# A change to a kernel

A Trainium2 kernel in Tile for eight cores. Each change is traced through the code before it is run; then its result is given, and at the end why.

## The inputs

From the reference program:

~~~python
D_MODEL = 1024
BATCH = 1
SEQ = 1024
DEPTH = 1
GRID_W = 64
CTX_LEN = 256
SSD_HEADS = 16
SSD_HEAD_DIM = 64
SSD_INNER = SSD_HEADS * SSD_HEAD_DIM
SSD_GROUPS = 2
SSD_STATE = 128
SSD_CONV = 5
SSD_CHUNK = 128
SSD_XBC = SSD_INNER + 2 * SSD_GROUPS * SSD_STATE
SSD_COLS = SSD_XBC + 2 * SSD_HEADS
FFT_GROUPS = 4
FFT_GROUP_DIM = 128
FFT_WIDTH = FFT_GROUPS * FFT_GROUP_DIM
GMLP_GROUPS = 4
GMLP_GROUP_DIM = 128
GMLP_WIDTH = GMLP_GROUPS * GMLP_GROUP_DIM
GMLP_CHUNK = 128
N_BRANCH = 3
D_FF = 2816
FFN_CONV = 3
EPS = 1e-6
OFF_DT = SSD_XBC
OFF_Z = SSD_COLS
OFF_FFT = OFF_Z + SSD_INNER
OFF_GMLP = OFF_FFT + FFT_WIDTH
OFF_GATE = OFF_GMLP + 2 * GMLP_WIDTH
IN_COLS = OFF_GATE + N_BRANCH * D_MODEL
IN_SPLIT = (OFF_DT, OFF_Z, OFF_FFT, OFF_GMLP, OFF_GATE)
kernel_name = "hybrid_ssd_fnet_gmlp_convffn_dit"
_first_inputs = setup_float32
_narrow_inputs = setup_float32
~~~

The reference program's inputs, by name, type and shape, before any split over the cores:

~~~text
x: bfloat16 [1, 1024, 1024]
c: bfloat16 [1, 1024]
ctx: bfloat16 [1, 256, 1024]
c_ctx: bfloat16 [1024]
w_mod: bfloat16 [1, 1024, 6144]
b_mod: bfloat16 [1, 6144]
norm1_w: bfloat16 [1, 1024]
w_in: bfloat16 [1, 1024, 7200]
ssd_conv_w: bfloat16 [1, 5, 1536]
ssd_conv_b: bfloat16 [1, 1536]
ssd_a_log: bfloat16 [1, 2, 16]
ssd_dt_bias: bfloat16 [1, 2, 16]
ssd_d: bfloat16 [1, 16]
ssd_norm_w: bfloat16 [1, 1024]
gmlp_w_s: bfloat16 [1, 4, 128, 128]
gmlp_b_s: bfloat16 [1, 4, 128]
w_ssd_o: bfloat16 [1, 1024, 1024]
w_fft_o: bfloat16 [1, 512, 1024]
w_gmlp_o: bfloat16 [1, 512, 1024]
w_out: bfloat16 [1, 1024, 1024]
norm2_w: bfloat16 [1, 1024]
ffn_w_up: bfloat16 [1, 1024, 5632]
ffn_conv_w: bfloat16 [1, 3, 5632]
ffn_conv_b: bfloat16 [1, 5632]
ffn_w_down: bfloat16 [1, 2816, 1024]
final_norm_w: bfloat16 [1024]
~~~

## The kernel

This version passes the check below. Parts that the changes do not touch are left out, as marked.

~~~python
import math
import numpy as np
import ml_dtypes
from concourse import mybir
import concourse.bass as bass
AF = mybir.ActivationFunctionType
OP = mybir.AluOpType
BF = mybir.dt.bfloat16
F32 = mybir.dt.float32
EPS = 1e-6
RG = [list(range(8))]
def input_shard_spec():
# ... lines 13 to 16 left out
def _consts():
    i = np.arange(128)
    k, q = i[:, None], i[None, :]
    ident = (k == q)
    cst = np.concatenate([ident, k <= q, k >= q, np.ones((128, 128)), k > q, k < q], axis=1)
    ang = 2 * np.pi * np.outer(i, i) / 128.0
    s = 1.0 / math.sqrt(128.0)
    dft = np.stack([np.concatenate([np.cos(ang[:, 64 * h:64 * h + 64]), np.sin(ang[:, 64 * h:64 * h + 64])], axis=1)
# ... lines 25 to 29 left out
        a = 2 * np.pi * ((l[:, :, None] * (2 * kk + par)[None, None, :]) % 1024) / 1024.0
        seq[:, :, par, 0, :] = np.cos(a).transpose(1, 0, 2) / 32.0
        seq[:, :, par, 1, :] = -np.sin(a).transpose(1, 0, 2) / 32.0
    b = ml_dtypes.bfloat16
    return cst.astype(np.float32).astype(b), dft.astype(b), seq.reshape(128, 8192).astype(b)
def kernel(tc, ins, outs):
    nc = tc.nc
    V, A, G, T, SY = nc.vector, nc.scalar, nc.gpsimd, nc.tensor, nc.sync
    DEP = mybir.DependencyInfo(mybir.DependencyClass.Sync, mybir.DependencyReason.DATA)
    def gate(load, after):
        if after is not None:
            tc.add_manual_dep(load.ins, after.ins.name, DEP, reason="pace")
        return load
    cst_np, dft_np, seq_np = _consts()
    cst_d = nc.inline_tensor(cst_np, name="cst_tab")
    dft_d = nc.inline_tensor(dft_np, name="dft_tab")
    seq_d = nc.inline_tensor(seq_np, name="seq_tab")
    pid = SY.partition_id()
    pida = A.partition_id()
    def mm(out, lhsT, rhs, start, stop):
        return T.matmul(out, lhsT, rhs, start=start, stop=stop)
    with tc.sbuf_pool(name="P", bufs=1) as P, tc.psum_pool(name="PS", bufs=8) as PP:
        def ps(shape, dt=F32):
            return PP.tile(shape, dt, tag="ps", name="ps")
        w_in = ins["w_in"][0].rearrange("(k p) c -> p k c", p=128)
        cst = P.tile([128, 6, 128], BF, name="cst")
# ... lines 56 to 65 stand in the diff
        fnwb = P.tile([128, 1024], BF, name="fnwb")
        ident = cst[:, 0, :]
        mh = P.tile([128, 2], F32, name="mh")
        V.memset(mh[:], -0.5)
        def rsq(ap):
            G.tensor_tensor(ap, ap, mh[:ap.shape[0], 0:ap.shape[1]], OP.pow)
        WA = P.tile([128, 8, 1024], BF, tag="WA", name="wssd")
# ... lines 73 to 127 stand in the diff
        sm1 = S.tile([128, 16, 2], F32, name="sm1")
        pm = ps([128, 4])
        for t in range(2):
            for k in range(8):
                mm(pm[:, 2 * t:2 * t + 2], wmod1[:, k, t * 128:(t + 1) * 128], sc[:, k, :], k == 0, k == 7)
        V.tensor_copy(sm1i[:], pm[:])
        with tc.collective(replica_groups=RG, shared_outs=[sm1[:]], sems=1) as cc:
# ... lines 135 to 141 stand in the diff
            A.activation(sq[:n, :], src[:n, :], AF.Square, accum_out=ss[:n, :])
            V.tensor_scalar(ss[:n, :], ss[:n, :], 1.0 / 1024, EPS, OP.mult, OP.add)
# ... lines 144 to 180 stand in the diff
            T.transpose(pf[:, k, :], w_f[:, k, :], ident)
        A.copy(w_fT[:], pf[:])
        for h in range(2):
            pw = ps([128, 4, 128])
            for k in range(4):
                mm(pw[:, k, :], w_fT[:, 4 * h + k, :], dftc[:], True, True)
            A.copy(w_tok[:, 4 * h:4 * h + 4, 256:384], pw[:])
        gate(SY.dma_start(out=w_tok[:, :, 384:768], in_=w_in[:, :, bass.ds(4128 + pid * 384, 384)]), last_mod)
        gate(SY.dma_start(out=wmod2[:], in_=wm[:, :, bass.ds(2048 + pid * 512, 512)]), last_mod)
        seqA = [P.tile([128, 2, 2, 2, 512], BF, tag="K20a%d" % h, name="seq%d" % h) for h in range(2)]
        for h in range(2):
            SY.dma_start(out=seqA[h][:], in_=seq_d[:, 4096 * h:4096 * h + 4096].rearrange(
                "p (c a b k) -> p c a b k", c=2, a=2, b=2))
        wsr = S.tile([128, 128], BF, name="wsr")
        gate(SY.dma_start(out=wsr[:], in_=ins["gmlp_w_s"][0][bass.ds(g4, 1), :, :].rearrange("a q s -> (a q) s")), last_mod)
# ... lines 196 to 204 stand in the diff
        pdt = ps([128, 10, 4])
# ... lines 206 to 228 stand in the diff
        eal = S.tile([128, 4], F32, name="eal")
        A.activation(eal[:], hcf[:, 4:8], AF.Exp)
        dtv = S.tile([128, 10, 4], F32, name="dtv")
        V.tensor_tensor(dtv[:], pdt[:], hcf[:, 0:4].unsqueeze(1).to_broadcast([128, 10, 4]), OP.add)
        dte = S.tile([128, 10, 4], F32, name="dte")
        A.activation(dte[:], dtv[:], AF.Abs)
        A.activation(dte[:], dte[:], AF.Exp, scale=-1.0)
        A.activation(dte[:], dte[:], AF.Ln, bias=1.0)
        dt = S.tile([128, 10, 4], F32, name="dt")
        V.scalar_tensor_tensor(dt[:], dtv[:], 0.0, dte[:], OP.max, OP.add)
        la = S.tile([128, 10, 4], F32, name="la")
        V.scalar_tensor_tensor(la[:], dt[:], -1.0, eal[:].unsqueeze(1).to_broadcast([128, 10, 4]), OP.mult, OP.mult)
        lhl = S.tile([128, 2, 40], BF, name="lhl")
        laf = la[:].rearrange("p c j -> p (c j)")
        V.tensor_copy(lhl[:, 0, :], laf)
        V.tensor_tensor(lhl[:, 1, :], laf, lhl[:, 0, :], OP.subtract)
        pcum = ps([128, 5, 40])
        for kd in range(5):
            for b in range(2):
                mm(pcum[:, kd, :], cst[:, kd + 1, :], lhl[:, b, :], b == 0, b == 1)
        E = S.tile([128, 5, 10, 4], F32, name="E")
        A.activation(E[:].rearrange("p a c j -> p a (c j)"), pcum[:], AF.Exp)
        Ein = S.tile([128, 8, 4], F32, name="Ein")
        V.tensor_copy(Ein[:, :, 0:2], E[:, 0, 0:8, 0:2])
        V.tensor_copy(Ein[:, :, 2:4], E[:, 1, 0:8, 2:4])
        idD = S.tile([128, 2, 128], BF, name="idD")
        for h in range(2):
            V.tensor_scalar(idD[:, h, :], ident, hcf[:, 8 + h:9 + h], None, OP.mult)
        sm2i = S.tile([128, 8], F32, name="sm2i")
        sm2 = S.tile([128, 32, 2], F32, name="sm2")
        pm2 = ps([128, 8])
        for t in range(4):
            for k in range(8):
                mm(pm2[:, 2 * t:2 * t + 2], wmod2[:, k, t * 128:(t + 1) * 128], sc[:, k, :], k == 0, k == 7)
        V.tensor_copy(sm2i[:], pm2[:])
        with tc.collective(replica_groups=RG, shared_outs=[sm2[:]], sems=1) as cc:
            inc = cc.remote_dma_broadcast_einops(sm2[:].rearrange("p (r t) v -> p r (t v)", r=8), sm2i[:],
# ... lines 266 to 272 stand in the diff
            for h in range(2):
                gb = S.tile([128, 4, 128], BF, tag="gb", name="gb", bufs=2)
                G.tensor_copy(gb[:], mod2[:, t0 + 4 * h:t0 + 4 * h + 4].unsqueeze(2).to_broadcast([128, 4, 128]))
# ... lines 276 to 282 stand in the diff
            V.tensor_copy(fcp[:, 2 * i:2 * i + 2, :], pfr[:].rearrange("p (a b) -> p a b", a=2))
        sz = S.tile([128, 8, 128], BF, tag="xn128", name="sz")
        uv = S.tile([128, 8, 128], BF, tag="xn32", name="uv")
        Pt = S.tile([128, 8, 128], BF, tag="sq", name="Pt")
        tokmm = []
        for c in range(8):
            pa = ps([128, 384])
            for k in range(8):
                i = mm(pa[:], hlT[:, k, c * 128:(c + 1) * 128], w_tok[:, k, 0:384], k == 0, k == 7)
            tokmm.append(i)
            tz = S.tile([128, 2, 128], F32, tag="tz", name="tz", bufs=2)
# ... lines 294 to 302 stand in the diff
        x_tok = S.tile([128, 10, 128], BF, tag="raw", bufs=2, name="x_tok")
        B_tok = S.tile([128, 10, 128], BF, tag="raw", bufs=2, name="B_tok")
        for src, dst in ((xT, x_tok), (BT, B_tok)):
            for (c0, n) in ((0, 8), (8, 2)):
                pt = ps([128, 8, 128], BF)
# ... lines 308 to 321 stand in the diff
            for q in range(2):
                c = 2 * c2 + q
                mm(pst[:, q, :], B_tok[:, c, :], xw[:, c, :, :].rearrange("p a e -> p (a e)"), True, True)
            A.copy(st[:, 2 * c2:2 * c2 + 2, :, :].rearrange("p c a e -> p c (a e)"), pst[:])
        prev = P.tile([128, 8, 4, 64], BF, tag="K4", name="prev")
        for d, eng, order in ((0, V, [8, 9] + list(range(8))), (1, G, [9, 8] + list(range(7, -1, -1)))):
            cur = None
            for n, c in enumerate(order):
                if c < 8:
                    A.copy(prev[:, c, 2 * d:2 * d + 2, :], cur[:])
                if n == 9:
                    break
                nxt = S.tile([128, 2, 64], F32, tag="S%d" % d, name="Sst", bufs=2)
                if n == 0:
                    eng.tensor_copy(nxt[:], st[:, c, 2 * d:2 * d + 2, :])
                elif d == 0:
                    for h in range(2):
                        eng.scalar_tensor_tensor(nxt[:, h, :], cur[:, h, :], E[:, 2, c, 2 * d + h:2 * d + h + 1],
                                                 st[:, c, 2 * d + h, :], OP.mult, OP.add)
                else:
# ... lines 342 to 353 stand in the diff
            L = S.tile([128, 2, 2, 128], BF, tag="L", name="L", bufs=3)
            A.activation(L[:].rearrange("p d h q -> p d (h q)"), pd[:], AF.Exp)
            pcb = ps([128, 128])
            o = off(c)
            mm(pcb[:], BT[:, o:o + 128], CT[:, o:o + 128], True, True)
            cbm = S.tile([128, 2, 128], BF, tag="cbm", name="cbm", bufs=2)
            V.tensor_tensor(cbm[:], pcb[:].unsqueeze(1).to_broadcast([128, 2, 128]), cst[:, 1:3, :], OP.mult)
            for h in range(2):
                V.tensor_tensor(L[:, :, h, :], L[:, :, h, :], cbm[:], OP.mult)
            py = ps([128, 384])
            for h in range(2):
                yh = py[:, 64 * h:64 * h + 64]
                mm(yh, idD[:, h, :], x_tok[:, c, 64 * h:64 * h + 64], True, False)
                for d in range(2):
                    mm(yh, L[:, d, h, :], xdt[:, c, 2 * d + h, :], False, d == 1)
            mm(py[:, 128:384], CT[:, o:o + 128], prev[:, c, :, :].rearrange("p a e -> p (a e)"), True, True)
            yo = S.tile([128, 4, 64], F32, tag="yo", name="yo", bufs=2)
            V.tensor_tensor(yo[:], py[:, 128:384].rearrange("p (a e) -> p a e", a=4),
                            Ein[:, c, :].unsqueeze(2).to_broadcast([128, 4, 64]), OP.mult)
# ... lines 373 to 379 stand in the diff
        T.transpose(pws[:], wsr[:], ident)
        A.mul(wsT[:], pws[:], 0.25)
        bs = S.tile([128, 1], F32, name="bs")
        V.tensor_scalar(bs[:], prm[:, BS:BS + 1], 0.5, None, OP.mult)
        psg = ps([128, 8, 64])
        mm(psg[:], wsT[:], uv[:, :, 64:128], True, True)
        V.scalar_tensor_tensor(fgsend[1][:], psg[:], bs[:], uv[:, :, 0:64], OP.add, OP.mult)
        Pf = S.tile([128, 2, 4, 128], BF, tag="w_fT", name="Pf")
        V.tensor_tensor(Pf[:, 0, :, :], Pt[:, 0:4, :], Pt[:, 4:8, :], OP.add)
        V.tensor_tensor(Pf[:, 1, :, :], Pt[:, 0:4, :], Pt[:, 4:8, :], OP.subtract)
        yfT = S.tile([64, 512, 2], BF, name="yfT")
        for par in range(2):
            pfy = ps([64, 512])
            n = 0
            for c in range(4):
                for b in range(2):
                    mm(pfy[:], Pf[:, par, c, 64 * b:64 * b + 64], seqA[c // 2][:, c % 2, par, b, :], n == 0, n == 7)
                    n += 1
            A.copy(yfT[:, :, par], pfy[:])
        ptf = ps([128, 8, 64], BF)
        yfv = yfT[:].rearrange("p a b -> p (a b)")
        for c in range(8):
            T.transpose(ptf[:, c, :], yfv[:, c * 128:(c + 1) * 128], ident[:64, :64])
        V.tensor_copy(fgsend[0][:], ptf[:])
        with tc.collective(replica_groups=RG, shared_outs=[f[:] for f in fgrecv], sems=2) as cc:
            for h in (1, 0):
                inc = cc.remote_dma_broadcast_einops(fgrecv[h][:], fgsend[h][:].rearrange("p s f -> p (s f)"),
# ... lines 407 to 413 stand in the diff
            for k in range(8):
                i = mm(pg[:], hlT[:, k, c * 128:(c + 1) * 128], w_tok[:, k, 384:768], k == 0, k == 7)
            gmm.append(i)
            A.activation(gsend[:, c, :], pg[:], AF.Tanh, scale=0.5)
        with tc.collective(replica_groups=RG, shared_outs=[grecv[:]], sems=1) as cc:
# ... lines 419 to 428 stand in the diff
            gate(SY.dma_start(out=WB[:, 4 * h:4 * h + 4, :], in_=wv(("w_fft_o", "w_gmlp_o")[h])), tokmm[1 + h])
# ... lines 430 to 436 stand in the diff
            wup[i] = view
            for s in range(2):
                gate(SY.dma_start(out=view[:, :, s, :], in_=wu[:, :, s, i, :]), after)
        for n, (tag, cnt) in enumerate((("K20a0", 1), ("K20a1", 1), ("K20b", 2), ("K12b", 1), ("K10", 1))):
            t = P.tile([128, cnt, 8, 2, 256], BF, tag=tag, name="wupk%d" % n)
            for q in range(cnt):
                i = [0, 1, 2, 4, 5][n] + q
                load_up(i, t[:, q], None)
# ... lines 445 to 460 stand in the diff
                    p12 = ps([128, 512])
                    for t in range(4):
                        mm(p12[:], fT[:, 4 * b + t, :], WB[:, 4 * b + t, h * 512:(h + 1) * 512], t == 0, t == 3)
                    V.scalar_tensor_tensor((ab, tb)[b][:, h, :], gfl[:, (1 + b) * 1024 + h * 512:(1 + b) * 1024 + h * 512 + 512],
                                           1.0, p12[:], OP.add, OP.mult)
# ... lines 466 to 485 stand in the diff
                p0 = ps([128, 512])
                for t in range(8):
                    mm(p0[:], yT[:, t, :], WA[:, t, h * 512:(h + 1) * 512], t == 0, t == 7)
                V.scalar_tensor_tensor(tb[:, h, :], gfl[:, h * 512:(h + 1) * 512], 1.0, p0[:], OP.add, OP.mult)
                V.tensor_tensor(m[:, h * 512:(h + 1) * 512], tb[:, h, :], ab[:, h, :], OP.add)
# ... lines 491 to 497 stand in the diff
            for h in range(2):
                hs = slice(h * 512, (h + 1) * 512)
# ... lines 500 to 507 stand in the diff
            V.tensor_scalar(r2[:], r2[:], 1.0 / 1024, EPS, OP.mult, OP.add)
            rsq(r2[:])
# ... lines 510 to 522 stand in the diff
                t = P.tile([128, 8, 1024], BF, tag=tag, name="wdn%d" % n)
                for q in range(0, cnt, 2):
                    SY.dma_start(out=t[:, q:q + 2, :], in_=wd[:, i0 + q:i0 + q + 2, :])
# ... lines 526 to 532 stand in the diff
                        for k in range(8):
                            mm(pu[:, s, q, :], wup[i2][:, k, s, q * 128:(q + 1) * 128], h2T[:, k, :], k == 0, k == 7)
                ca = M.tile([128, 2, 2, 128], F32, tag="ca", name="ca", bufs=3)
                for s in range(2):
                    for q in range(2):
                        ti = s * 22 + 2 * i2 + q
                        A.activation(ca[:, s, q, :], pu[:, s, q, :], AF.Identity, bias=fcp[:, 3, ti:ti + 1],
                                     scale=fcp[:, 1, ti:ti + 1])
                        cr = ca[:, s, q, :].rearrange("p (r t) -> p r t", r=2)
                        pr = pu[:, s, q, :].rearrange("p (r t) -> p r t", r=2)
                        V.scalar_tensor_tensor(cr[:, :, 1:64], pr[:, :, 0:63], fcp[:, 0, ti:ti + 1], cr[:, :, 1:64],
                                               OP.mult, OP.add)
                        V.scalar_tensor_tensor(cr[:, :, 0:63], pr[:, :, 1:64], fcp[:, 2, ti:ti + 1], cr[:, :, 0:63],
                                               OP.mult, OP.add)
# ... lines 547 to 556 stand in the diff
                V.tensor_tensor(tb[:, h, :], pdn[h][:], g12b[:, 1, hs], OP.mult)
                V.tensor_tensor(xr[:, hs], xr[:, hs], tb[:, h, :], OP.add)
                A.activation(x2sq[:, hs], xr[:, hs], AF.Square, accum_out=s3[:, h:h + 1])
# ... lines 560 to 566 stand in the diff
                V.scalar_tensor_tensor(fo[:, hs], xr[:, hs], r2[:], fnwb[:, hs], OP.mult, OP.mult)
            with tc.collective(replica_groups=RG, shared_outs=[f[:] for f in fin], sems=2) as cc:
                for h in range(2):
                    inc = cc.remote_dma_broadcast_einops(fin[h][:], fo[:, h * 512:(h + 1) * 512],
                                                         remote_sem=cc.sems[h], repeat="R p f -> S p R f")
                for h in range(2):
                    cc.wait_inc(cc.sems[h], inc, acquire=[fin[h][:]])
            ov = outs[0][0].rearrange("(r p) f -> p r f", r=8)
            for h in range(2):
                SY.dma_start(out=ov[:, :, h * 512:(h + 1) * 512], in_=fin[h][:])
~~~

## The check

Each version is built for the chip and then run in the instruction-level simulator with its race detector on. The run must end, and the outputs must be finite and agree with the reference within bounds. A version can fail by a data race, a semaphore race, a deadlock, NaN or inf, wrong values, a read of memory that it has not written, or a refusal by the build. The simulator fills memory that was never written with NaN and refuses most reads of bytes that still belong to an earlier tile. Tile gives a tile its slot at its first write; tiles of one tag take their slots in the order in which the code first writes them, while other ready work may be reordered; a deadlock over slots is found when the kernel is built.

## Change 1, to the kernel above

~~~diff
--- before.py
+++ after.py
@@ -56,10 +56,12 @@
         x_own = P.tile([128, 1024], BF, name="x_own")
         grecv = P.tile([128, 8, 384], BF, name="grecv")
         fgrecv = [P.tile([128, 8, 64], BF, name="fgrecv%d" % h) for h in range(2)]
-        yrecv = P.tile([128, 8, 128], BF, name="yrecv")
-        prm = P.tile([128, 96], F32, name="prm")
+        yrecv = P.tile([128, 8, 130], BF, name="yrecv")
+        prmA = P.tile([128, 56], F32, name="prmA")
+        prm = P.tile([128, 40], F32, name="prm")
         fcp = P.tile([128, 4, 44], F32, name="fcp")
-        gsn = P.tile([128, 4], F32, name="gsn")
+        own = P.tile([128, 8, 160], BF, tag="own", name="own")
+        ab = P.tile([128, 2, 512], F32, name="ab")
         A2 = P.tile([128, 8], F32, name="A2")
         SH2 = P.tile([128, 8], F32, name="SH2")
         g12b = P.tile([128, 2, 1024], BF, name="g12b")
@@ -73,55 +75,51 @@
         WB = P.tile([128, 8, 1024], BF, tag="WB", name="wfg")
         WC = P.tile([128, 8, 1024], BF, tag="WC", name="wout")
         hlT = P.tile([128, 8, 1280], BF, tag="K20b", name="hlT")
-        ev = [P.tile([128, 8, 4, 160], BF, tag="K20a%d" % h, name="ev%d" % h) for h in range(2)]
+        ev = [P.tile([128, 2, 8, 2, 160], BF, tag="K20a%d" % h, name="ev%d" % h) for h in range(2)]
         wmod1 = P.tile([128, 8, 256], BF, tag="K4", name="wmod1")
         wmod2 = P.tile([128, 8, 512], BF, tag="K10", name="wmod2")
         w_tok = P.tile([128, 8, 768], BF, tag="K12b", name="w_tok")
         S_ctx = tc.sbuf_pool(name="S", bufs=1)
         S = S_ctx.__enter__()
+        pre = S.tile([128, 1], F32, name="pre")
+        A.activation(pre[:], mh[:, 0:1], AF.Silu)
+        grp = pid // 4
+        g4 = pid // 2
+        offs = [pid * 128, 1024 + grp * 128, 1280 + grp * 128]
         cv = S.tile([128, 2, 8], BF, name="cv")
         A.dma_start(out=cv[:, 0, :], in_=ins["c"][0].rearrange("(p k) -> p k", p=128))
         A.dma_start(out=cv[:, 1, :], in_=ins["c_ctx"].rearrange("(p k) -> p k", p=128))
+        cstr = cst_d[:, :].rearrange("p (a b) -> p a b", a=6)
+        A.dma_start(out=cst[:, 0, :], in_=cstr[:, 0, :])
+        prowA = S.tile([56, 128], BF, name="prowA")
+        A.dma_start(out=prowA[0:8, :], in_=ins["norm1_w"][0].rearrange("(a b) -> a b", b=128))
+        A.dma_start(out=prowA[8:56, :], in_=ins["b_mod"][0].rearrange("(a b) -> a b", b=128))
         wm = ins["w_mod"][0].rearrange("(p k) c -> p k c", p=128)
         SY.dma_start(out=x_own[:], in_=ins["x"][0])
-        c_own = S.tile([32, 1024], BF, tag="c_own", name="c_own")
+        c_own = P.tile([32, 1024], BF, tag="c_own", name="c_own")
         SY.dma_start(out=c_own[:], in_=ins["ctx"][0])
-        SY.dma_start(out=cst[:], in_=cst_d[:, :].rearrange("p (a b) -> p a b", a=6))
         SY.dma_start(out=wmod1[:], in_=wm[:, :, bass.ds(pid * 256, 256)])
-        prow = S.tile([96, 128], BF, name="prow")
-        V.memset(prow[:], 0.0)
-        A.dma_start(out=prow[0:8, :], in_=ins["norm1_w"][0].rearrange("(a b) -> a b", b=128))
-        A.dma_start(out=prow[8:16, :], in_=ins["norm2_w"][0].rearrange("(a b) -> a b", b=128))
-        A.dma_start(out=prow[16:64, :], in_=ins["b_mod"][0].rearrange("(a b) -> a b", b=128))
-        A.dma_start(out=prow[64:72, :], in_=ins["ssd_norm_w"][0].rearrange("(a b) -> a b", b=128))
-        grp = pid // 4
-        g4 = pid // 2
+        w_xbc = P.tile([128, 8, 3, 128], BF, tag="wx", name="w_xbc")
+        SY.dma_start(out=w_xbc[:, :, 2, :], in_=w_in[:, :, bass.ds(offs[2], 128)])
+        w_dt = S.tile([128, 8, 2, 2], BF, name="w_dt")
+        for d in range(2):
+            SY.dma_start(out=w_dt[:, :, d, :], in_=w_in[:, :, bass.ds(1536 + 16 * d + pid * 2, 2)])
+        prow = S.tile([40, 128], BF, name="prow")
+        SY.dma_start(out=cst[:, 1:6, :], in_=cstr[:, 1:6, :])
+        SY.dma_start(out=prow[0:8, :], in_=ins["norm2_w"][0].rearrange("(a b) -> a b", b=128))
+        SY.dma_start(out=prow[8:16, :], in_=ins["ssd_norm_w"][0].rearrange("(a b) -> a b", b=128))
         cw = ins["ssd_conv_w"][0]
         cbv = ins["ssd_conv_b"]
-        offs = [pid * 128, 1024 + grp * 128, 1280 + grp * 128]
-        for j in range(3):
-            SY.dma_start(out=prow[72 + 5 * j:77 + 5 * j, :], in_=cw[:, bass.ds(offs[j], 128)])
-            SY.dma_start(out=prow[87 + j:88 + j, :], in_=cbv[:, bass.ds(offs[j], 128)])
-        SY.dma_start(out=prow[90:91, :], in_=ins["gmlp_b_s"][0][bass.ds(g4, 1), :])
+        for j in (2, 0, 1):
+            SY.dma_start(out=prow[16 + 5 * j:21 + 5 * j, :], in_=cw[:, bass.ds(offs[j], 128)])
+            SY.dma_start(out=prow[31 + j:32 + j, :], in_=cbv[:, bass.ds(offs[j], 128)])
+        SY.dma_start(out=prow[34:35, :], in_=ins["gmlp_b_s"][0][bass.ds(g4, 1), :])
         hc = S.tile([128, 10], BF, name="hc")
         SY.dma_start(out=hc[:, 0:4].rearrange("p (a b) -> p a b", a=2),
                      in_=ins["ssd_dt_bias"][0][:, bass.ds(pid * 2, 2)].partition_broadcast(128))
         SY.dma_start(out=hc[:, 4:8].rearrange("p (a b) -> p a b", a=2),
                      in_=ins["ssd_a_log"][0][:, bass.ds(pid * 2, 2)].partition_broadcast(128))
         SY.dma_start(out=hc[:, 8:10], in_=ins["ssd_d"][0][bass.ds(pid * 2, 2)].partition_broadcast(128))
-        w_xbc = S.tile([128, 8, 3, 128], BF, tag="wx", name="w_xbc")
-        for j in range(3):
-            SY.dma_start(out=w_xbc[:, :, j, :], in_=w_in[:, :, bass.ds(offs[j], 128)])
-        w_dt = S.tile([128, 8, 2, 2], BF, name="w_dt")
-        for d in range(2):
-            SY.dma_start(out=w_dt[:, :, d, :], in_=w_in[:, :, bass.ds(1536 + 16 * d + pid * 2, 2)])
-        w_f = S.tile([128, 8, 128], BF, tag="acc", name="w_f")
-        SY.dma_start(out=w_f[:], in_=w_in[:, :, bass.ds(2592 + g4 * 128, 128)])
-        dftc = S.tile([128, 128], BF, name="dftc")
-        SY.dma_start(out=dftc[:], in_=dft_d[bass.ds(pid, 1), :, :].rearrange("a p c -> (a p) c"))
-        SY.dma_start(out=w_tok[:, :, 0:128], in_=w_in[:, :, bass.ds(1568 + pid * 128, 128)])
-        SY.dma_start(out=w_tok[:, :, 128:192], in_=w_in[:, :, bass.ds(3104 + pid * 64, 64)])
-        SY.dma_start(out=w_tok[:, :, 192:256], in_=w_in[:, :, bass.ds(3616 + pid * 64, 64)])
         sc = S.tile([128, 8, 2], BF, name="silc")
         A.activation(sc[:].rearrange("p k v -> p v k"), cv[:], AF.Silu)
         sm1i = S.tile([128, 4], F32, name="sm1i")
@@ -135,7 +133,6 @@
             inc = cc.remote_dma_broadcast_einops(sm1[:].rearrange("p (r t) v -> p r (t v)", r=8), sm1i[:],
                                                  remote_sem=cc.sems[0], repeat="R p f -> S p R f")
             cc.wait_inc(cc.sems[0], inc, acquire=[sm1[:]])
-        own = S.tile([128, 8, 160], BF, name="own")
         for src, n, o in ((x_own, 128, 0), (c_own, 32, 128)):
             sq = S.tile([128, 1024], BF, tag="sq", name="sq")
             ss = S.tile([128, 1], F32, tag="ss%d" % n, name="ss")
@@ -144,37 +141,64 @@
             rsq(ss[:n, :])
             xn = S.tile([128, 1024], BF, tag="xn%d" % n, name="xn")
             V.tensor_scalar(xn[:n, :], src[:n, :], ss[:n, :], None, OP.mult)
-            pt = ps([128, 8, 128], BF)
-            for k in range(8):
-                T.transpose(pt[:, k, 0:n], xn[:n, k * 128:(k + 1) * 128], ident[:n, :n])
-            if n == 128:
-                V.tensor_copy(own[:, :, o:o + n], pt[:, :, 0:n])
-            else:
-                A.copy(own[:, :, o:o + n], pt[:, :, 0:n])
-        with tc.collective(replica_groups=RG, shared_outs=[e[:] for e in ev], sems=2) as cc:
-            for h in range(2):
+            for h in range(2):
+                pt = ps([128, 4, 128], BF)
+                for k in range(4):
+                    T.transpose(pt[:, k, 0:n], xn[:n, (4 * h + k) * 128:(4 * h + k + 1) * 128], ident[:n, :n])
+                if n == 128 and h == 0:
+                    V.tensor_copy(own[:, 4 * h:4 * h + 4, o:o + n], pt[:, :, 0:n])
+                else:
+                    A.copy(own[:, 4 * h:4 * h + 4, o:o + n], pt[:, :, 0:n])
+        with tc.collective(replica_groups=RG, shared_outs=[e[:] for e in ev], sems=4) as cc:
+            for h in range(4):
                 inc = cc.remote_dma_broadcast_einops(
-                    ev[h][:].rearrange("p r k t -> p r (k t)"),
-                    own[:, 4 * h:4 * h + 4, :].rearrange("p k t -> p (k t)"),
+                    ev[h // 2][:, h % 2].rearrange("p r k t -> p r (k t)"),
+                    own[:, 2 * h:2 * h + 2, :].rearrange("p k t -> p (k t)"),
                     remote_sem=cc.sems[h], repeat="R p f -> S p R f")
-            for h in range(2):
-                cc.wait_inc(cc.sems[h], inc, acquire=[ev[h][:]])
-        ptp = ps([128, 96], BF)
-        T.transpose(ptp[:], prow[:], ident[:96, :96])
-        V.tensor_copy(prm[:], ptp[:])
-        NW1, NW2, BM, SNW, CW, CB, BS = 0, 8, 16, 64, 72, 87, 90
+            for h in range(4):
+                cc.wait_inc(cc.sems[h], inc, acquire=[ev[h // 2][:, h % 2]])
+        ownf = own[:].rearrange("p k t -> p (k t)")
+        warm = ps([128, 512])
+        for i in range(22):
+            mm(warm[:], own[:, 0, 0:128], ownf[:, 0:512], True, True)
+        ptp = ps([128, 56], BF)
+        T.transpose(ptp[:], prowA[:], ident[:56, :56])
+        V.tensor_copy(prmA[:], ptp[:])
+        NW1, BM = 0, 8
         mod1 = S.tile([128, 16, 2], F32, name="mod1")
-        V.tensor_tensor(mod1[:], sm1[:], prm[:, BM:BM + 16].unsqueeze(2).to_broadcast([128, 16, 2]), OP.add)
+        V.tensor_tensor(mod1[:], sm1[:], prmA[:, BM:BM + 16].unsqueeze(2).to_broadcast([128, 16, 2]), OP.add)
         A1 = S.tile([128, 8, 2], F32, name="A1")
         V.scalar_tensor_tensor(A1[:], mod1[:, 8:16, :], 1.0,
-                               prm[:, NW1:NW1 + 8].unsqueeze(2).to_broadcast([128, 8, 2]), OP.add, OP.mult)
-        last_mod = None
+                               prmA[:, NW1:NW1 + 8].unsqueeze(2).to_broadcast([128, 8, 2]), OP.add, OP.mult)
+        first_mod = None
         for k in range(8):
-            e = ev[k // 4]
-            last_mod = V.tensor_scalar(hlT[:, k, 0:1024].rearrange("p (r t) -> p r t", r=8), e[:, :, k % 4, 0:128],
-                                       A1[:, k, 0:1], mod1[:, k, 0:1], OP.mult, OP.add)
-            V.tensor_scalar(hlT[:, k, 1024:1280].rearrange("p (r t) -> p r t", r=8), e[:, :, k % 4, 128:160],
+            e = ev[k // 4][:, (k // 2) % 2]
+            lat_o = hlT[:, k, 0:1024].rearrange("p (r t) -> p r t", r=8)
+            if k % 4 == 3:
+                A.activation(lat_o, e[:, :, k % 2, 0:128], AF.Identity, bias=mod1[:, k, 0:1], scale=A1[:, k, 0:1])
+            else:
+                i = V.tensor_scalar(lat_o, e[:, :, k % 2, 0:128], A1[:, k, 0:1], mod1[:, k, 0:1], OP.mult, OP.add)
+                first_mod = first_mod or i
+            G.tensor_scalar(hlT[:, k, 1024:1280].rearrange("p (r t) -> p r t", r=8), e[:, :, k % 2, 128:160],
                             A1[:, k, 1:2], mod1[:, k, 1:2], OP.mult, OP.add)
+        ptp2 = ps([128, 40], BF)
+        T.transpose(ptp2[:, 0:35], prow[0:35, :], ident[:35, :35])
+        V.tensor_copy(prm[:, 0:35], ptp2[:, 0:35])
+        NW2, SNW, CW, CB, BS = 0, 8, 16, 31, 34
+        dg = S.tile([128, 2, 5, 128], BF, name="dg")
+        for j in range(2):
+            for t in range(5):
+                (V if t < 3 else G).tensor_scalar(dg[:, j, t, :], ident, prm[:, CW + 5 * j + t:CW + 5 * j + t + 1], None, OP.mult)
+        last_mod = first_mod
+        for j in (0, 1):
+            gate(SY.dma_start(out=w_xbc[:, :, j, :], in_=w_in[:, :, bass.ds(offs[j], 128)]), first_mod)
+        w_f = S.tile([128, 8, 128], BF, tag="acc", name="w_f")
+        gate(SY.dma_start(out=w_f[:], in_=w_in[:, :, bass.ds(2592 + g4 * 128, 128)]), first_mod)
+        dftc = S.tile([128, 128], BF, name="dftc")
+        gate(SY.dma_start(out=dftc[:], in_=dft_d[bass.ds(pid, 1), :, :].rearrange("a p c -> (a p) c")), first_mod)
+        gate(SY.dma_start(out=w_tok[:, :, 0:128], in_=w_in[:, :, bass.ds(1568 + pid * 128, 128)]), first_mod)
+        gate(SY.dma_start(out=w_tok[:, :, 128:192], in_=w_in[:, :, bass.ds(3104 + pid * 64, 64)]), first_mod)
+        gate(SY.dma_start(out=w_tok[:, :, 192:256], in_=w_in[:, :, bass.ds(3616 + pid * 64, 64)]), first_mod)
         w_fT = S.tile([128, 8, 128], BF, tag="w_fT", name="w_fT")
         pf = ps([128, 8, 128], BF)
         for k in range(8):
@@ -196,9 +220,9 @@
         frow = [S.tile([88, 128], BF, name="frow%d" % i) for i in range(2)]
         fw = ins["ffn_conv_w"][0].rearrange("j (a b) -> j a b", b=128)
         for j in range(3):
-            gate(A.dma_start(out=frow[j // 2][44 * (j % 2):44 * (j % 2) + 44, :], in_=fw[j]), last_mod)
-        gate(A.dma_start(out=frow[1][44:88, :], in_=ins["ffn_conv_b"][0].rearrange("(a b) -> a b", b=128)), last_mod)
-        gate(A.dma_start(out=fnwb[:], in_=ins["final_norm_w"][:].partition_broadcast(128)), last_mod)
+            gate(SY.dma_start(out=frow[j // 2][44 * (j % 2):44 * (j % 2) + 44, :], in_=fw[j]), last_mod)
+        gate(SY.dma_start(out=frow[1][44:88, :], in_=ins["ffn_conv_b"][0].rearrange("(a b) -> a b", b=128)), last_mod)
+        gate(SY.dma_start(out=fnwb[:], in_=ins["final_norm_w"][:].partition_broadcast(128)), last_mod)
         cT = [S.tile([128, 1284], BF, name="cT%d" % j) for j in range(3)]
         def off(c):
             return c * 128 if c < 8 else 1028 + (c - 8) * 128
@@ -206,23 +230,33 @@
         for c in range(10):
             for k in range(8):
                 mm(pdt[:, c, :], hlT[:, k, c * 128:(c + 1) * 128], w_dt[:, k, :, :].rearrange("p a b -> p (a b)"), k == 0, k == 7)
-        for j in range(3):
+        for j in (2, 0, 1):
             raw = S.tile([128, 1288], BF, tag="raw", name="raw", bufs=2)
             V.memset(raw[:, 0:2], 0.0)
             V.memset(raw[:, 1026:1030], 0.0)
             V.memset(raw[:, 1286:1288], 0.0)
-            for (t0, n, o) in ((0, 512, 2), (512, 512, 514), (1024, 256, 1030)):
+            for n3, (t0, n, o) in enumerate(((0, 512, 2), (512, 512, 514), (1024, 256, 1030))):
                 pr = ps([128, 512])
                 for k in range(8):
                     mm(pr[:, :n], w_xbc[:, k, j, :], hlT[:, k, t0:t0 + n], k == 0, k == 7)
-                A.copy(raw[:, o:o + n], pr[:, :n])
-            acc = S.tile([128, 1284], F32, tag="acc", name="acc")
-            V.tensor_scalar(acc[:], raw[:, 0:1284], prm[:, CW + 5 * j:CW + 5 * j + 1], prm[:, CB + j:CB + j + 1],
-                            OP.mult, OP.add)
-            for t in range(1, 5):
-                V.scalar_tensor_tensor(acc[:], raw[:, t:t + 1284], prm[:, CW + 5 * j + t:CW + 5 * j + t + 1], acc[:],
-                                       OP.mult, OP.add)
-            A.activation(cT[j][:], acc[:], AF.Silu)
+                if n3 == 0:
+                    V.tensor_copy(raw[:, o:o + n], pr[:, :n])
+                else:
+                    A.copy(raw[:, o:o + n], pr[:, :n])
+            cb = prm[:, CB + j:CB + j + 1]
+            if j == 2:
+                acc = S.tile([128, 1284], F32, tag="acc", name="acc")
+                V.tensor_scalar(acc[:], raw[:, 0:1284], prm[:, CW + 5 * j:CW + 5 * j + 1], cb, OP.mult, OP.add)
+                for t in range(1, 5):
+                    V.scalar_tensor_tensor(acc[:], raw[:, t:t + 1284], prm[:, CW + 5 * j + t:CW + 5 * j + t + 1], acc[:],
+                                           OP.mult, OP.add)
+                A.activation(cT[j][:], acc[:], AF.Silu)
+            else:
+                for (t0, n) in ((0, 512), (512, 512), (1028, 256)):
+                    pc = ps([128, 512])
+                    for t in range(5):
+                        mm(pc[:, :n], dg[:, j, t, :], raw[:, t0 + t:t0 + t + n], t == 0, t == 4)
+                    A.activation(cT[j][:, t0:t0 + n], pc[:, :n], AF.Silu, bias=cb)
         xT, BT, CT = cT
         hcf = S.tile([128, 10], F32, name="hcf")
         V.tensor_copy(hcf[:], hc[:])
@@ -266,7 +300,7 @@
                                                  remote_sem=cc.sems[0], repeat="R p f -> S p R f")
             cc.wait_inc(cc.sems[0], inc, acquire=[sm2[:]])
         mod2 = S.tile([128, 32], F32, name="mod2")
-        V.tensor_tensor(mod2[:], sm2[:, :, 0], prm[:, BM + 16:BM + 48], OP.add)
+        V.tensor_tensor(mod2[:], sm2[:, :, 0], prmA[:, BM + 16:BM + 48], OP.add)
         V.scalar_tensor_tensor(A2[:], mod2[:, 16:24], 1.0, prm[:, NW2:NW2 + 8], OP.add, OP.mult)
         V.tensor_copy(SH2[:], mod2[:, 8:16])
         for gi, t0 in ((0, 0), (1, 24)):
@@ -276,7 +310,7 @@
                 pg = ps([128, 4, 128])
                 for k in range(4):
                     mm(pg[:, k, :], gb[:, k, :], ident, True, True)
-                A.copy(g12b[:, gi, h * 512:(h + 1) * 512], pg[:].rearrange("p a b -> p (a b)"))
+                A.mul(g12b[:, gi, h * 512:(h + 1) * 512], pg[:].rearrange("p a b -> p (a b)"), (0.5, 1.0)[gi])
         for i in range(2):
             pfr = ps([128, 88], BF)
             T.transpose(pfr[:], frow[i][:], ident[:88, :88])
@@ -294,9 +328,8 @@
             x2 = S.tile([128, 128], F32, tag="x2", name="x2", bufs=2)
             A.copy(Pt[:, c, :], pa[:, 256:384])
             A.activation(tz[:, 0, :], pa[:, 0:128], AF.Tanh, scale=0.5)
-            A.activation(x2[:], pa[:, 128:256], AF.Square)
-            V.tensor_scalar(x2[:], x2[:], 0.044715, 1.0, OP.mult, OP.add)
-            V.tensor_tensor(x2[:], x2[:], pa[:, 128:256], OP.mult)
+            A.activation(x2[:], pa[:, 128:256], AF.Square, scale=math.sqrt(0.044715))
+            V.scalar_tensor_tensor(x2[:], x2[:], 1.0, pa[:, 128:256], OP.add, OP.mult)
             A.activation(tz[:, 1, :], x2[:], AF.Tanh, scale=math.sqrt(2 / math.pi))
             V.scalar_tensor_tensor(sz[:, c, :], tz[:, 0, :], 1.0, pa[:, 0:128], OP.add, OP.mult)
             V.scalar_tensor_tensor(uv[:, c, :], tz[:, 1, :], 1.0, pa[:, 128:256], OP.add, OP.mult)
@@ -308,14 +341,18 @@
                 for c in range(n):
                     T.transpose(pt[:, c, :], src[:, off(c0 + c):off(c0 + c) + 128], ident)
                 V.tensor_copy(dst[:, c0:c0 + n, :], pt[:, 0:n, :])
-        xdt = P.tile([128, 10, 4, 64], BF, tag="K10", name="xdt")
+        xdt = P.tile([128, 8, 4, 64], BF, tag="K10", name="xdt")
         xw = S.tile([128, 10, 4, 64], BF, name="xw")
+        wE = S.tile([128, 10, 4], F32, name="wE")
         for d in range(2):
-            o4 = xdt[:, :, 2 * d:2 * d + 2, :]
-            V.tensor_tensor(o4, x_tok[:].rearrange("p c (h e) -> p c h e", h=2),
-                            dt[:, :, 2 * d:2 * d + 2].unsqueeze(3).to_broadcast([128, 10, 2, 64]), OP.mult)
-            V.tensor_tensor(xw[:, :, 2 * d:2 * d + 2, :], o4,
-                            E[:, 3 + d, :, 2 * d:2 * d + 2].unsqueeze(3).to_broadcast([128, 10, 2, 64]), OP.mult)
+            V.tensor_tensor(wE[:, :, 2 * d:2 * d + 2], E[:, 3 + d, :, 2 * d:2 * d + 2], dt[:, :, 2 * d:2 * d + 2], OP.mult)
+        xt4 = x_tok[:].rearrange("p c (h e) -> p c h e", h=2)
+        for d in range(2):
+            V.tensor_tensor(xw[:, :, 2 * d:2 * d + 2, :], xt4,
+                            wE[:, :, 2 * d:2 * d + 2].unsqueeze(3).to_broadcast([128, 10, 2, 64]), OP.mult)
+        for d in range(2):
+            G.tensor_tensor(xdt[:, :, 2 * d:2 * d + 2, :], xt4[:, 0:8],
+                            dt[:, 0:8, 2 * d:2 * d + 2].unsqueeze(3).to_broadcast([128, 8, 2, 64]), OP.mult)
         st = S.tile([128, 10, 4, 64], BF, tag="acc", name="st")
         for c2 in range(5):
             pst = ps([128, 2, 256])
@@ -342,12 +379,13 @@
                     eng.tensor_tensor(nxt[:], cur[:], E[:, 2, c, 2 * d:2 * d + 2].unsqueeze(2).to_broadcast([128, 2, 64]), OP.mult)
                     eng.tensor_tensor(nxt[:], nxt[:], st[:, c, 2 * d:2 * d + 2, :], OP.add)
                 cur = nxt
-        ysend = S.tile([128, 8, 128], BF, tag="c_own", name="ysend")
+        ysend = P.tile([128, 8, 130], BF, tag="c_own", name="ysend")
+        yssq = S.tile([128, 8], F32, name="yssq")
         for c in range(8):
             R = S.tile([128, 2, 2, 128], BF, tag="R", name="R", bufs=3)
             for d in range(2):
                 for h in range(2):
-                    V.tensor_scalar(R[:, d, h, :], cst[:, 1 + d, :], la[:, c, 2 * d + h:2 * d + h + 1], None, OP.mult)
+                    G.tensor_scalar(R[:, d, h, :], cst[:, 1 + d, :], la[:, c, 2 * d + h:2 * d + h + 1], None, OP.mult)
             pd = ps([128, 2, 256])
             for d in range(2):
                 mm(pd[:, d, :], cst[:, 4 + d, :], R[:, d, :, :].rearrange("p h q -> p (h q)"), True, True)
@@ -373,7 +411,13 @@
             yy = S.tile([128, 128], F32, tag="yy", name="yy", bufs=2)
             V.tensor_tensor(yy[:], yo[:, 0:2, :].rearrange("p a e -> p (a e)"), yo[:, 2:4, :].rearrange("p a e -> p (a e)"), OP.add)
             V.tensor_tensor(yy[:], yy[:], py[:, 0:128], OP.add)
-            V.tensor_tensor(ysend[:, c, :], yy[:], sz[:, c, :], OP.mult)
+            V.tensor_tensor(ysend[:, c, 0:128], yy[:], sz[:, c, :], OP.mult)
+            A.activation(yy[:], ysend[:, c, 0:128], AF.Square, accum_out=yssq[:, c:c + 1])
+        V.tensor_copy(ysend[:].rearrange("p c f -> p (c f)").bitcast(F32).rearrange("p (c f) -> p c f", c=8)[:, :, 64], yssq[:])
+        with tc.collective(replica_groups=RG, shared_outs=[yrecv[:]], sems=1) as cc:
+            inc = cc.remote_dma_broadcast_einops(yrecv[:], ysend[:].rearrange("p s f -> p (s f)"),
+                                                 remote_sem=cc.sems[0], rearrange="R p (S f) -> S p R f")
+            cc.wait_inc(cc.sems[0], inc, acquire=[yrecv[:]])
         fgsend = [S.tile([128, 8, 64], BF, name="fgsend%d" % h) for h in range(2)]
         wsT = S.tile([128, 128], BF, name="wsT")
         pws = ps([128, 128], BF)
@@ -407,7 +451,7 @@
                                                      remote_sem=cc.sems[h], rearrange="R p (S f) -> S p R f")
             for h in (1, 0):
                 cc.wait_inc(cc.sems[h], inc, acquire=[fgrecv[h][:]])
-        gsend = S.tile([128, 8, 384], BF, tag="wx", name="gsend")
+        gsend = P.tile([128, 8, 384], BF, tag="wx", name="gsend")
         gmm = []
         for c in range(8):
             pg = ps([128, 384])
@@ -419,10 +463,6 @@
             inc = cc.remote_dma_broadcast_einops(grecv[:], gsend[:].rearrange("p s f -> p (s f)"),
                                                  remote_sem=cc.sems[0], rearrange="R p (S f) -> S p R f")
             cc.wait_inc(cc.sems[0], inc, acquire=[grecv[:]])
-        with tc.collective(replica_groups=RG, shared_outs=[yrecv[:]], sems=1) as cc:
-            inc = cc.remote_dma_broadcast_einops(yrecv[:], ysend[:].rearrange("p s f -> p (s f)"),
-                                                 remote_sem=cc.sems[0], rearrange="R p (S f) -> S p R f")
-            cc.wait_inc(cc.sems[0], inc, acquire=[yrecv[:]])
         def wv(name, p=128):
             return ins[name][0].rearrange("(k p) c -> p k c", p=p)
         for h in range(2):
@@ -430,7 +470,9 @@
         for h in range(2):
             gate(SY.dma_start(out=WA[:, 4 * h:4 * h + 4, :], in_=wv("w_ssd_o")[:, 4 * h:4 * h + 4, :]), tokmm[4 + h])
         for h in range(2):
-            gate(SY.dma_start(out=WC[:, 4 * h:4 * h + 4, :], in_=wv("w_out")[:, 4 * h:4 * h + 4, :]), gmm[h])
+            gate(SY.dma_start(out=WC[:, 4 * h:4 * h + 4, :], in_=wv("w_out")[:, 4 * h:4 * h + 4, :]), tokmm[6 + h])
+        for k in range(8):
+            G.tensor_tensor(WC[:, k, :], WC[:, k, :], g12b[:, 0, :], OP.mult)
         wu = ins["ffn_w_up"][0].rearrange("(k p) (s i c) -> p k s i c", p=128, s=2, c=256)
         wup = [None] * 11
         def load_up(i, view, after):
@@ -445,16 +487,15 @@
         S_ctx.__exit__(None, None, None)
         with tc.sbuf_pool(name="M", bufs=1, reuse_waits="tile") as M:
             for i in range(6, 11):
-                t = M.tile([128, 8, 2, 256], BF, tag="wm", bufs=4, name="wupm%d" % i)
+                t = M.tile([128, 8, 2, 256], BF, tag="wm", bufs=3, name="wupm%d" % i)
                 load_up(i, t[:], None)
-            fT = M.tile([128, 8, 128], BF, name="fT")
+            fT = P.tile([128, 8, 128], BF, tag="own", name="fT")
             ptm = ps([128, 8, 128], BF)
             for h in range(2):
                 for t in range(4):
                     T.transpose(ptm[:, 4 * h + t, :], fgrecv[h][:, 2 * t:2 * t + 2, :].rearrange("p a b -> p (a b)"), ident)
             V.tensor_copy(fT[:], ptm[:])
             gfl = grecv[:].rearrange("p r f -> p (r f)")
-            ab = M.tile([128, 2, 512], F32, name="ab")
             tb = M.tile([128, 2, 512], F32, name="tb")
             for h in range(2):
                 for b in range(2):
@@ -466,20 +507,20 @@
                 G.tensor_tensor(ab[:, h, :], ab[:, h, :], tb[:, h, :], OP.add)
             yss = M.tile([128, 2], F32, name="yss")
             yn = M.tile([128, 1024], BF, tag="yn", name="yn")
-            yfl = yrecv[:].rearrange("p r f -> p (r f)")
-            for g in range(2):
-                A.activation(yn[:, g * 512:(g + 1) * 512], yfl[:, g * 512:(g + 1) * 512], AF.Square,
-                             accum_out=yss[:, g:g + 1])
+            yfb = yrecv[:].rearrange("p r f -> p (r f)").bitcast(F32).rearrange("p (g r f) -> p g r f", g=2, r=4)
+            V.reduce_sum(yss[:], yfb[:, :, :, 64], axis=mybir.AxisListType.X)
             V.tensor_scalar(yss[:], yss[:], 1.0 / 2048, EPS, OP.mult, OP.add)
             rsq(yss[:])
             for g in range(2):
-                V.tensor_scalar(yn[:, g * 512:(g + 1) * 512], yfl[:, g * 512:(g + 1) * 512], yss[:, g:g + 1], 0.5,
-                                OP.mult, OP.mult)
+                V.tensor_scalar(yn[:, g * 512:(g + 1) * 512].rearrange("p (r f) -> p r f", r=4),
+                                yrecv[:, 4 * g:4 * g + 4, 0:128], yss[:, g:g + 1], 0.5, OP.mult, OP.mult)
             yT = M.tile([128, 8, 128], BF, name="yT")
-            pty = ps([128, 8, 128], BF)
-            for t in range(8):
-                T.transpose(pty[:, t, :], yn[:, t * 128:(t + 1) * 128], ident)
-            V.tensor_tensor(yT[:], pty[:], prm[:, SNW:SNW + 8].unsqueeze(2).to_broadcast([128, 8, 128]), OP.mult)
+            for g in range(2):
+                pty = ps([128, 4, 128], BF)
+                for t in range(4):
+                    T.transpose(pty[:, t, :], yn[:, (4 * g + t) * 128:(4 * g + t + 1) * 128], ident)
+                V.tensor_tensor(yT[:, 4 * g:4 * g + 4, :], pty[:],
+                                prm[:, SNW + 4 * g:SNW + 4 * g + 4].unsqueeze(2).to_broadcast([128, 4, 128]), OP.mult)
             m = M.tile([128, 1024], BF, tag="m", name="m")
             mT = M.tile([128, 8, 128], BF, name="mT")
             for h in range(2):
@@ -491,7 +532,7 @@
                 ptq = ps([128, 4, 128], BF)
                 for t in range(4):
                     T.transpose(ptq[:, t, :], m[:, (4 * h + t) * 128:(4 * h + t + 1) * 128], ident)
-                A.mul(mT[:, 4 * h:4 * h + 4, :], ptq[:], 0.5)
+                A.copy(mT[:, 4 * h:4 * h + 4, :], ptq[:])
             xr = M.tile([128, 1024], F32, name="xr")
             x2sq = M.tile([128, 1024], BF, tag="yn", name="x2sq")
             s2 = M.tile([128, 2], F32, name="s2")
@@ -500,8 +541,7 @@
                 po = ps([128, 512])
                 for t in range(8):
                     mm(po[:], mT[:, t, :], WC[:, t, hs], t == 0, t == 7)
-                V.tensor_tensor(xr[:, hs], po[:], g12b[:, 0, hs], OP.mult)
-                V.tensor_tensor(xr[:, hs], xr[:, hs], x_own[:, hs], OP.add)
+                V.tensor_tensor(xr[:, hs], po[:], x_own[:, hs], OP.add)
                 A.activation(x2sq[:, hs], xr[:, hs], AF.Square, accum_out=s2[:, h:h + 1])
             r2 = M.tile([128, 1], F32, name="r2")
             V.tensor_tensor(r2[:], s2[:, 0:1], s2[:, 1:2], OP.add)
@@ -510,13 +550,16 @@
             xn2 = M.tile([128, 1024], BF, tag="m", name="xn2")
             V.tensor_scalar(xn2[:], xr[:], r2[:], None, OP.mult)
             h2T = M.tile([128, 8, 128], BF, name="h2T")
-            pth = ps([128, 8, 128], BF)
+            pths = [ps([128, 4, 128], BF) for _ in range(2)]
             for t in range(8):
-                T.transpose(pth[:, t, :], xn2[:, t * 128:(t + 1) * 128], ident)
+                pth = pths[t % 2][:, t // 2:t // 2 + 1, :]
+                T.transpose(pth[:, 0, :], xn2[:, t * 128:(t + 1) * 128], ident)
+            for t in range(8):
+                pth = pths[t % 2][:, t // 2:t // 2 + 1, :]
                 if t % 2 == 0:
-                    V.tensor_scalar(h2T[:, t, :], pth[:, t, :], A2[:, t:t + 1], SH2[:, t:t + 1], OP.mult, OP.add)
+                    V.tensor_scalar(h2T[:, t, :], pth[:, 0, :], A2[:, t:t + 1], SH2[:, t:t + 1], OP.mult, OP.add)
                 else:
-                    A.activation(h2T[:, t, :], pth[:, t, :], AF.Identity, bias=SH2[:, t:t + 1], scale=A2[:, t:t + 1])
+                    A.activation(h2T[:, t, :], pth[:, 0, :], AF.Identity, bias=SH2[:, t:t + 1], scale=A2[:, t:t + 1])
             wd = ins["ffn_w_down"][0].rearrange("(i p) c -> p i c", p=128)
             wdn = []
             for n, (tag, i0, cnt) in enumerate((("WB", 0, 8), ("WA", 8, 8), ("WC", 16, 6))):
@@ -526,7 +569,7 @@
                 wdn += [t[:, q, :] for q in range(cnt)]
             gT = M.tile([128, 22, 128], BF, name="gT")
             pdn = [ps([128, 512]) for _ in range(2)]
-            for i2 in range(11):
+            def up(i2):
                 pu = ps([128, 2, 2, 128])
                 for s in range(2):
                     for q in range(2):
@@ -547,10 +590,17 @@
                 sa = M.tile([128, 2, 128], F32, tag="sa", name="sa", bufs=2)
                 A.activation(sa[:], ca[:, 0, :, :], AF.Silu)
                 G.tensor_tensor(gT[:, 2 * i2:2 * i2 + 2, :], sa[:], ca[:, 1, :, :], OP.mult)
+            def down(i2):
                 for q in range(2):
                     i = 2 * i2 + q
                     for h in range(2):
                         mm(pdn[h][:], gT[:, i, :], wdn[i][:, h * 512:(h + 1) * 512], i == 0, i == 21)
+            for i2 in range(11):
+                up(i2)
+                if i2 >= 2:
+                    down(i2 - 2)
+            down(9)
+            down(10)
             s3 = M.tile([128, 2], F32, name="s3")
             for h in range(2):
                 hs = slice(h * 512, (h + 1) * 512)
@@ -560,7 +610,7 @@
             V.tensor_tensor(r2[:], s3[:, 0:1], s3[:, 1:2], OP.add)
             V.tensor_scalar(r2[:], r2[:], 1.0 / 1024, EPS, OP.mult, OP.add)
             rsq(r2[:])
-            fo = M.tile([128, 1024], BF, name="fo")
+            fo = M.tile([128, 1024], BF, tag="yn", name="fo")
             fin = [P.tile([128, 8, 512], BF, tag="K20a%d" % h, name="fin%d" % h) for h in range(2)]
             for h in range(2):
                 hs = slice(h * 512, (h + 1) * 512)
~~~

### Trace

1. The hunks, in order:
 - Tiles: `yrecv` has 130 columns; `prm` is split into `prmA` and `prm`; `own` and `ab` move to P; `gsn` goes.
 - Loads: `ev` is re-laid in quarters; `c_own` and `w_xbc` move to P; `pre` and `prowA` are new; loads are reordered.
 - `own` uses two PSUM tiles per source, four semaphores, 22 warm matmuls; modulation splits over V, A, G; `dg` is new; loads are gated on `first_mod`.
 - `frow` and `fnwb` loads move to SY; two convolutions move to the PE.
 - `prmA` feeds `mod2`; `g12b` gate 0 is halved; the GELU is fused.
 - `xdt` has 8 chunks on G, with `wE`; `R` is on G; `ysend` carries `yssq`, and its collective moves up.
 - `gsend` moves to P; `WC` is scaled in place.
 - `wm` has 3 buffers; `fT` uses tag `own`; the sums of y are received; `pty` and `pths` are split; `up`/`down` are skewed; `fo` uses tag `yn`.

2. Parameter rows. `prowA` gets rows 0:8 and 8:56, so `BM=8`, and `BM+16:BM+48` is 24:56, in bounds. `prow` gets 0:8, 8:16, then 16:21, 21:26, 26:31, biases 31, 32, 33, and 34. Does the lost memset leave an unwritten row in the transpose? It reads `prow[0:35, :]`, all written. The output count is odd: the Trainium skill (PSUM) says that a 2-byte transpose zeroes the half-word after an odd count. That is column 35 of a 40-column tile, and the copy takes `0:35`. Closed.

3. Broadcast quarters. `ev[h // 2][:, h % 2]` is [128, 8, 2, 160]; send h carries `own[:, 2h:2h+2]`.
 For k=0 the reader takes ev[0], half 0, row 0; for k=5, ev[1], half 0, row 1; for k=7, ev[1], half 1, row 1. Each names source k.
 Each quarter has its own semaphore and its own `acquire`. All four transfers are broadcasts of the same kind, so the last `inc` fits each wait.

4. Warm matmuls. `ownf[:, 0:512]` ends inside k=3 (3*160=480), in the first half, which both sources write. The output is 512 fp32, one bank, never read; its slot can be freed after the last matmul. A later write of `fT` in tag `own` is far behind the sends and matmuls that release it.

5. Gating. At k=0 the V branch runs, so `first_mod` is set; k=3 and k=7 use A. Does gating on the first modulation let `seqA` overwrite `ev` early? Both use tags K20a0/K20a1, so the first write of `seqA` waits for every reader of `ev`, the G and A ones included. Those readers need `sm1`, `prmA` and the quarters, whose loads precede `seqA` on SY or run on A. No cycle.

6. Convolution on the PE. For t0=0, t=4: `raw[4:516]`; for t0=1028, t=4: `raw[1032:1288]`, the exact end. Output column i sums raw[i+t]·w_t, as the removed form did. Columns 1024:1028 of `cT[0]`, `cT[1]` stay unwritten. Are they read? `off(8)` is 1028 and `off(9)` is 1156, ending at 1284; chunk 7 ends at 1024. Not read. `dg` holds bf16 weights, exact since the inputs are bf16. Tag `acc` is w_f, acc (j=2), st in that order; the w_f transposes come earlier on the PE.

7. `xdt`. The y matmul reads `xdt[:, c, ...]` for c in 0..7, so 8 chunks suffice; `xw` keeps 10. `wE` is E·dt, then times x: the same product. `G.tensor_tensor` reads SBUF only, with three free dimensions. `R` on G reads `cst` and `la`, also SBUF. The Trainium skill bars GpSimd from PSUM; none of the moved G operands is there.

8. Packed sums. A row of `ysend` is 260 bytes; fp32 index 64 of 65 is byte 256, a multiple of 4, and is exactly bf16 columns 128:130. So every sent byte is written. `accum_out=yssq[:, c:c + 1]` squares the rounded bf16 values. On receipt 1040 bf16 are 520 fp32, `g=2, r=4`, f=65; index 64 over r sums four cores, 512 channels. The scale 1/2048 still matches doubled y (4*512). The low half of a float can look like a bf16 NaN. The printed consumers read only 0:128 as bf16 and the sum as fp32; the transfer is a copy. Whether a copy is checked for NaN is not shown, so a small risk remains.

9. `WC` scaling. In `pg` every partition holds the gate of column n, so multiplying `WC[:, k, :]` by `g12b[:, 0, :]` scales output columns. The 0.5 moves from `mT` to `g12b` gate 0; gate 1 has 1.0. G waits for the load, and po's matmuls wait for G. `tokmm[6 + h]` reaches index 7, which exists. The GELU gives (0.044715x²+1)x, with one PSUM operand on V.

10. Feed-forward queueing. With `bufs=3`, tiles 6, 7, 8 fill and tile 9 needs up(6) done; up(6) follows down(3), which needs `wdn`, loaded by later SY code. Is that a cycle? Different tags may be reordered: tile 10 already waited for up(6) with four buffers, then behind down(0) to down(5), and the `wdn` tags are free once WB, WA and WC are read. Ready `wdn` loads can precede the blocked ones. The skew emits down(0)..down(8), then 9 and 10; each chain starts at i=0 and stops at 21. PSUM order is pu0, pu1, pu2, then the two `pdn`; eight slots suffice.

11. Other slots. `pths[0]` holds t=0, 2, 4, 6 and `pths[1]` the odd ones, so V and A read separate banks. `fo` in tag `yn` follows the last `x2sq` write. `gsend` and `w_xbc` are both 6144 bytes; `ysend` is 2080 against 2048 for `c_own`.

12. Space. P grows by 14,896 bytes (32 + 2560 + 4096 + 2080 + 6144 − 16), to about 150,728. S loses 10,752 and gains about 3,012 (`prowA` 256, `pre` 4, `dg` 2560, `wE` 160, `yssq` 32), to about 60,564: 211,292 together, just below the about 208 KiB that the Trainium skill gives as usable. Does that refuse the build? The same method gives the old P plus M 135,832 + 73,216 = 209,048 before small tiles, also below it, and that version builds. So this sum fits, by about 1,500 bytes before the padding of small tiles, which is close. M falls by 16,384, P plus M by about 1,488; P plus S rises by about 7,156.

13. Weighing. No ordering, shape or value fault follows. What is left open is the P plus S space, and less so raw float bits sent as bf16. The riskiest new access is the packed sum, closed by `[:, :, 64], yssq[:])`, which writes exactly the two extra columns before the send. The forecast is a pass, with a build refusal over space the main alternative.

Verdict before the run: it passes the check (chance of passing: 69 in 100).

### Result

The version produced NaN or inf.

~~~text
concourse.bass_interp.WorkerFailure: Worker process crashed during simulation: 5 (exit code 1)
Worker 5 raised bass_rust.NonfiniteError: ysend_977 has 1 nan elements, 0.006009615384615385%
~~~

## Trying a fix

Step 8 left this risk open. One NaN at 0.0060096 percent means 16640 elements, 128 by 130: one destination's slice of `ysend_977`. The low half of one fp32 sum reads as a bf16 NaN. A repair can send finite bf16 values that keep the sum's precision: high part plus remainder.

~~~diff
--- before.py
+++ after.py
@@ -414,5 +414,6 @@
             V.tensor_tensor(ysend[:, c, 0:128], yy[:], sz[:, c, :], OP.mult)
             A.activation(yy[:], ysend[:, c, 0:128], AF.Square, accum_out=yssq[:, c:c + 1])
-        V.tensor_copy(ysend[:].rearrange("p c f -> p (c f)").bitcast(F32).rearrange("p (c f) -> p c f", c=8)[:, :, 64], yssq[:])
+        V.tensor_copy(ysend[:, :, 128], yssq[:])
+        V.tensor_tensor(ysend[:, :, 129], yssq[:], ysend[:, :, 128], OP.subtract)
         with tc.collective(replica_groups=RG, shared_outs=[yrecv[:]], sems=1) as cc:
             inc = cc.remote_dma_broadcast_einops(yrecv[:], ysend[:].rearrange("p s f -> p (s f)"),
@@ -508,6 +509,7 @@
             yss = M.tile([128, 2], F32, name="yss")
             yn = M.tile([128, 1024], BF, tag="yn", name="yn")
-            yfb = yrecv[:].rearrange("p r f -> p (r f)").bitcast(F32).rearrange("p (g r f) -> p g r f", g=2, r=4)
-            V.reduce_sum(yss[:], yfb[:, :, :, 64], axis=mybir.AxisListType.X)
+            ysr = M.tile([128, 8], F32, name="ysr")
+            V.tensor_tensor(ysr[:], yrecv[:, :, 128], yrecv[:, :, 129], OP.add)
+            V.reduce_sum(yss[:], ysr[:].rearrange("p (g r) -> p g r", g=2), axis=mybir.AxisListType.X)
             V.tensor_scalar(yss[:], yss[:], 1.0 / 2048, EPS, OP.mult, OP.add)
             rsq(yss[:])
~~~

Columns 128 and 129 now hold the rounded sum and its rounded remainder, both finite whenever the sum is, and their fp32 addition restores about 16 bits. The same 130 columns are written before the send. `ysr` adds 32 bytes to M, which is small. The main remaining risk is a wrong value or a race later in the kernel that the NaN stop hid. Chance of passing: 85 in 100.

The patched version passed the check.

The run confirms that the build and the simulator accept finite bf16 pairs in `ysend`; the patched version was not run on a chip. The patch removes what the check refused: no raw half of a float is sent any more. It satisfies the simulator's test for finite values and mends no fault that a chip would meet in the plain copy. It keeps the packed sums, the 130 columns and the early collective, and gives up part of the fp32 precision, one Vector subtraction and one Vector addition. The send and receive hunks were tested only together. No other printed line bitcasts.

## Why change 1 failed

The deciding rule is read off the message, whose share gives 128 by 130 elements, the bf16 count of a slice: the simulator tests what the send reads in the dtype of the view it is read through, here bf16 because the send takes `ysend[:]` with no bitcast, whatever type the later readers take the bytes as. A value that is sent as a plain copy through a bf16 view, as here, must therefore be finite as bf16 in each of its elements.

Before the change only products rounded to bf16 travelled in `ysend`, and each receiver took the squares' sums itself with `accum_out=yss[:, g:g + 1]`. No raw bits were in the tile.

On a chip only the checker objects: source and destination are both bf16, the Trainium skill (DMA) lists plain copy as memcpy, and the printed readers take the pair as fp32.

The trace in hindsight. Step 8 went wrong. It saw that "The low half of a float can look like a bf16 NaN", then leaned on the receiver's readers and called the rest "a small risk". It left open whether a copy is checked for NaN, yet called the risk small without counting how often such a pattern occurs. The check in the text lists NaN or inf as a failure of its own, beside its demand that the outputs be finite.

The declared type was printed: `ysend = P.tile([128, 8, 130], BF, ...)`, and the send reads `ysend[:]` with no bitcast, so in that type. With roughly random low bits, eight all-ones bits over 1024 values per core give about four hits, so the risk was close to certain if sent tiles are tested. Step 13 then named the same line as closing the packed sum, because it writes the two extra columns; being written was not the question.

Step 12 left the space open, and the build went through, so that did not decide the case.

To carry over. When fp32 values are bitcast into a bf16 tile that is sent, ask what each 16-bit half reads as in the dtype of the view that the send reads, and, where the low bits are roughly random, multiply the 1 in 256 chance of an all-ones exponent by the number of values.
